# A change to a kernel

A Trainium2 kernel in raw Bass. Each change is traced through the code before it is run; then its result is given, and at the end why.

## The inputs

From the reference program:

~~~python
D_MODEL = 1024
BATCH = 1
SEQ = 256
DEPTH = 2
CHUNK = 64
MEM_LEN = 256
Q_BLOCK = 128
N_MIXERS = 2
DA_HEADS = 6
DA_HEAD_DIM = 64
DA_WIDTH = DA_HEADS * 2 * DA_HEAD_DIM
HG_HEADS = 6
HG_KEY_DIM = 128
HG_VAL_DIM = 128
HG_KEY_WIDTH = HG_HEADS * HG_KEY_DIM
HG_VAL_WIDTH = HG_HEADS * HG_VAL_DIM
MEM_HEADS = 4
MEM_HEAD_DIM = 64
MEM_WIDTH = MEM_HEADS * MEM_HEAD_DIM
MIX_WIDTH = DA_WIDTH + MEM_WIDTH
D_FF_DENSE = 2816
N_EXPERTS = 8
TOP_K = 2
D_FF_EXPERT = 3584
EPS = 1e-6
MASK_VALUE = -1e30
N_A = (DEPTH + 1) // 2
N_B = DEPTH // 2
F32 = jnp.float32
RET_HEADS = 4
RET_DK = 256
RET_DV = 512
RET_CHUNK = 128
MLA_HEADS = 8
MLA_NOPE = 128
MLA_ROPE = 64
MLA_V = 128
MLA_Q_RANK = 256
MLA_KV_RANK = 256
ATTN_Q_BLOCK = 128
MOBA_HEADS = 16
MOBA_DH = D_MODEL // MOBA_HEADS
MOBA_BLOCK = 256
MOBA_TOPK = 3
MOBA_Q_CHUNK = 32
ROPE_THETA = 10000.0
LN_EPS = 1e-5
RMS_EPS = 1e-6
NEG = -1e30
DN_ALPHA = (2.0 * DEPTH) ** 0.25
DN_BETA = (8.0 * DEPTH) ** -0.25
N_ODD = DEPTH // 2
def setup_inputs(seed=0):
    out = dict(first_inputs(seed))
    for name, value in second_inputs(seed + 1).items():
        if name != "x":
            out[name + "_2"] = value
    for name, value in third_inputs(seed + 2).items():
        if name != "x":
            out[name + "_3"] = value
    return out
def setup_inputs(seed=0):
    import zlib
    import numpy as np
    out = dict(_drawn_inputs(seed))
    spreads = {}
    factors = {'a_mem_norm': 8.0,
     'b_out_norm': 3.324,
     'b_mem_norm': 8.0,
     'q_norm_even_2': 8.0,
     'kv_norm_even_2': 8.0,
     'norm_post_3': 2.958,
     'mlstm_conv_b_3': 2.692}
    for name, (base, spread) in spreads.items():
        noise = np.random.default_rng([zlib.crc32(name.encode()), seed]).standard_normal(out[name].shape)
        drawn = base * np.exp(spread * noise) if base else spread * noise
        out[name] = __import__('jax').numpy.asarray(drawn.astype(out[name].dtype))
    for name, factor in factors.items():
        out[name] = (out[name] * factor).astype(out[name].dtype)
    return out
~~~

## The kernel

This version passes the check below. Parts that the changes do not touch are left out, as marked.

~~~python
from contextlib import ExitStack, contextmanager
import numpy as np
import concourse.bass as bass
from concourse import mybir
F32 = mybir.dt.float32
F32R = mybir.dt.float32r
I32 = mybir.dt.int32
U32 = mybir.dt.uint32
ACT = mybir.ActivationFunctionType
ALU = mybir.AluOpType
AX_X = mybir.AxisListType.X
ds = bass.ds
P = 128
S = 256
TT = S // P
# ... lines 16 to 18 left out
SLOT = 4096
# ... lines 20 to 23 left out
def constant_arrays():
# ... lines 25 to 52 left out
    pair = np.zeros((P, P))
    for i in range(0, P, 2):
        pair[i, i + 1], pair[i + 1, i] = -1.0, 1.0
# ... lines 56 to 59 left out
    c["pair_rot"], c["half_rot"] = pair.T, half.T
# ... lines 61 to 66 left out
    end = np.arange(n_cmp) * 16 + 31
# ... lines 68 to 72 left out
    rows, at = [], {}
    def add(key, name, offset, n):
        at[key] = sum(r[2] for r in rows)
# ... lines 76 to 98 left out
        self.eng, self.sem, self.n = eng, sem, 0
# ... lines 100 to 106 left out
    def sem(self, name):
        s = self.stack.enter_context(self.nc.semaphore(name, num=self.sems[self.n]))
        self.n += 1
        return s
# ... lines 111 to 125 left out
def run(kind, w, c0, src, evict, on="act", count=1, width=512, nk=DC, k0=0, acc=1, n=S, tiles=TT,
        rows=P, loads=None, bias=None, pieces=None, source=None, halves=None):
    half = nk // 2
    def whole(p):
        def part(a, b):
            rows = w[(k0 + a) * P:(k0 + b) * P, :].rearrange("(k p) c -> p k c", p=P)
            cols = c0 + p * width
            return (lambda slot: slot[:, a * width:b * width].rearrange("p (k c) -> p k c", k=b - a),
                    rows[:, :, ds(cols, width)])
# ... lines 135 to 141 left out
    r.parts = (2 if width >= 2 * P else 1) if r.split else 0
    r.per_turn = SLOTS
    w_ = width // max(r.parts, 1)
    grid = lambda slot: slot[:, 0:nk * width].rearrange("p (k c) -> p k c", k=nk)
    r.by_rows = r.split and kind == "T" and r.parts == 2
# ... lines 147 to 165 left out
class Stream:
# ... lines 167 to 172 left out
        self.at = 0
    def add(self, runs):
        self.jobs.append(runs)
        self.starts.append(len(self.flat))
        for r in runs:
# ... lines 178 to 180 left out
            self.halves += r.count * r.parts
            self.pairs += r.count * (r.parts == 2)
    def place(self, r, i, j):
# ... lines 184 to 190 left out
        m.bank, m.before = group % SLOTS, i + group // SLOTS
        m.halves = i * (per * r.parts) + (r.halves + j * r.parts)
        m.pairs = i * (per * (r.parts == 2)) + (r.pairs + j * (r.parts == 2))
# ... lines 194 to 215 left out
        end = min(nxt + SLOTS, len(self.flat))
# ... lines 217 to 220 left out
    def round_weights(self, act, m, halves=(0, 1)):
        k = self.k
        for h in halves[0:m.r.parts]:
            if h == 0:
                act.wait_ge(k.panel_loaded[m.slot], (m.uses + 1) * 32)
            if h == 0 and m.r.parts == 2:
# ... lines 227 to 230 left out
            b = h + 2 - m.r.parts
            src = m.r.part_view(k.ring[:, m.slot, :], m.j, h)
            k.nc.scalar.activation(self.part(k.w_hi, b, m), src, ACT.Copy).then_inc(k.hi_ready, 1)
    def rest_of_weights(self, dve, m, halves=(0, 1)):
        k = self.k
        for h in halves[0:m.r.parts]:
            dve.wait_ge(k.hi_ready, m.halves + (h + 1))
            b = h + 2 - m.r.parts
            src = m.r.part_view(k.ring[:, m.slot, :], m.j, h)
            k.nc.vector.tensor_tensor(self.part(k.w_lo, b, m), src, self.part(k.w_hi, b, m).bitcast(F32),
                                      ALU.subtract).then_inc(k.lo_ready, 1)
# ... lines 242 to 252 left out
    def begins_early(self, i):
        return 0 < i < len(self.jobs) and self.jobs[i][0].parts == 2 and self.jobs[i][0].kind != "routed"
# ... lines 255 to 288 left out
    def products(self, pe, m, by_chunk=False):
# ... lines 290 to 297 left out
        for h in range(max(r.parts, 1)):
            kind = r.kinds[h]
            if r.split:
                pe.wait_ge(k.lo_ready, m.halves + (h + 1))
                b = h + 2 - r.parts
                w_hi, w_lo = self.part(k.w_hi, b, m), self.part(k.w_lo, b, m)
                passes = ((w_hi, src[0]), (w_hi, src[1]), (w_lo, src[0])) if kind in ("F", "R") else \
                    ((w_hi, src[0]), (w_lo, src[0]), (w_hi, src[1]))
            else:
                passes = ((k.ring[:, m.slot, 0:nk * width].rearrange("p (k c) -> p k c", k=nk), src),)
            for o in range(width // P if kind == "F" else r.tiles):
# ... lines 309 to 322 left out
                for c in range(nk):
# ... lines 324 to 327 left out
                    for i, (w, x) in enumerate(passes):
                        if r.kind == "R":
                            lhs, rhs = (k.w_hi, k.w_lo)[i // 2][:, 1, c * width:c * width + P], x[:, c, :]
# ... lines 331 to 340 left out
            if h == 0 and r.parts == 2:
                last.then_inc(k.first_half_used, 1)
        last.then_inc(k.panel_used, 1)
    def stage(self, name, side=None, extra=(), source=(), features=None, norm=False, heads=None,
# ... lines 345 to 352 left out
        with stage(k, name) as st:
# ... lines 354 to 372 left out
            def quads(q):
                return [(i, slice(4 * i, min(4 * i + 4, source[q][0].shape[1]))) for i in range(2)]
# ... lines 375 to 379 left out
            def low_parts(q):
                values, high, low = source[q]
                for i, at in quads(q):
                    if at.start < values.shape[1]:
                        nc.vector.wait_ge(source_high, 2 * q + i + 1)
                        nc.vector.tensor_tensor(low[:, at, :], values[:, at, :], high[:, at, :].bitcast(F32),
                                                ALU.subtract).then_inc(self.source_split, 1)
# ... lines 387 to 396 left out
            def _(pe):
# ... lines 398 to 404 left out
                for r in runs:
                    if not beside and not features:
                        self.each(pe, r, lambda m: self.products(pe, m))
                        continue
                    for p in range(r.count):
                        self.products(pe, self.place(r, 0, p), by_chunk=features and r is runs[0] and p == 0)
                        if not beside:
                            continue
# ... lines 413 to 476 left out
        at = x[:, :, ds(p * 512, 512)]
# ... lines 478 to 481 left out
def column(k, key, c=0):
    return k.cols[:, COL[key] + c:COL[key] + c + 1]
def features_of(k, st, banks, x, out, gain=None, shift=None):
# ... lines 485 to 489 left out
    def pair(c):
        return 2 * (c // 2) + 2
# ... lines 492 to 501 left out
    def high(c):
        if shifts_first(c):
            if c % 2:
                return
            nc.scalar.wait_ge(turned, pair(c))
# ... lines 507 to 512 left out
        nc.scalar.wait_ge(turned, pair(c))
# ... lines 514 to 518 left out
    def low(c):
        hi = out[0][:, c, :].bitcast(F32)
        nc.vector.wait_ge(high_ready, pair(c))
        if gain is not None and shift is None:
            nc.vector.scalar_tensor_tensor(out[1][:, c, :], chunk(c), gain(c), hi, ALU.mult,
                                           ALU.subtract).then_inc(split, 1)
# ... lines 525 to 531 left out
        nc.vector.tensor_tensor(out[1][:, c, :], chunk(c), hi, ALU.subtract).then_inc(split, 1)
    low_shifted = st.sem("low_shifted") if shift else None
    return turn, high, low, split
def layer_scales(k, st, halves, w_gain, w_bias, moments=True):
# ... lines 536 to 548 left out
    def normalise():
# ... lines 550 to 555 left out
        for t in range(TT):
            nc.vector.scalar_tensor_tensor(x[:, t, :], x[:, t, :], k.moments[:, t, 0:1], k.rows[:, 0, :], ALU.subtract,
# ... lines 558 to 577 left out
    free = [b for b in range(2 * SLOTS + 2) if b // 2 != bank][0:2 * TT]
# ... lines 579 to 602 left out
def scales_of(k, st, eps=1e-6):
# ... lines 604 to 669 left out
def normed_features(k, name, x, out, gain=None, shift=None, eps=1e-6, second=None, zeros=None):
    nc = k.nc
    with stage(k, name) as st:
# ... lines 673 to 708 left out
        def _(dve):
# ... lines 710 to 721 left out
            for c in range(DC):
                dve.wait_ge(high_ready, c // 2 + 1)
                low, hi = out[1][:, c, :], out[0][:, c, :].bitcast(F32)
                if second:
                    nc.vector.scalar_tensor_tensor(second[0][1][:, c, :], chunk(c), second[1](c),
                                                   second[0][0][:, c, :].bitcast(F32), ALU.mult, ALU.subtract)
                if gain is None:
                    nc.vector.tensor_tensor(low, chunk(c), hi, ALU.subtract)
                elif shift is None:
                    nc.vector.scalar_tensor_tensor(low, chunk(c), gain(c), hi, ALU.mult, ALU.subtract)
                else:
                    o(nc.vector.tensor_scalar(chunk(c), chunk(c), gain(c), shift(c), ALU.mult, ALU.add))
                    nc.vector.tensor_tensor(low, chunk(c), hi, ALU.subtract)
# ... lines 735 to 744 left out
def feature_norm(k, name, x, heads, per, out, tmp, eps, pieces, center=False, gain=None, one_gain=None, shift=None,
                 gate=None):
    nc = k.nc
    with stage(k, name) as st:
# ... lines 749 to 809 left out
        def _(dve):
# ... lines 811 to 841 left out
            for s in range(n + 1):
                if s < n and center:
                    dve.wait_ge(sums_ready, s + 1)
                    nc.vector.tensor_tensor(of(x, s), of(x, s), spread(sums(0, s), s), ALU.subtract).then_inc(centred, 1)
# ... lines 846 to 853 left out
def head_steps(k, st, parts, gain, tmp, gate=None):
    nc = k.nc
    x, hi, lo = parts
# ... lines 857 to 859 left out
    free = 2 * next(b for b in range(SLOTS) if b not in taken)
# ... lines 861 to 864 left out
    pair = lambda y, p: y[:, 2 * p:2 * p + 2, :].rearrange("p h n -> p (h n)")
# ... lines 866 to 869 left out
    def squares():
        for p in range(pairs):
            nc.scalar.activation(pair(tmp, p), pair(x, p), ACT.Square).then_inc(squared, 1)
        nc.scalar.activation(pair(hi, pairs), pair(x, pairs), ACT.Copy).then_inc(high_ready, 1)
        nc.scalar.wait_ge(sums_ready, 1)
        nc.scalar.activation(root, k.ps[0:rows, 6, 0:P], ACT.Sqrt, bias=k.eps_cols[0:rows, 0:1]).then_inc(root_ready, 1)
    def high():
        for p in range(pairs):
            nc.scalar.wait_ge(normed, p + 1)
            nc.scalar.activation(pair(hi, p), pair(x, p), ACT.Copy).then_inc(high_ready, 1)
# ... lines 880 to 899 left out
    def matrices():
# ... lines 901 to 905 left out
        if gate is not None:
            for p in range(pairs):
                nc.vector.wait_ge(squared, p + 1)
                nc.vector.scalar_tensor_tensor(pair(x, p), pair(x, p), gain, pair(gate, p), ALU.mult,
                                               ALU.mult).then_inc(gated, 1)
    def scale():
        nc.vector.wait_ge(root_ready, 1)
        nc.vector.reciprocal(root, root).then_inc(inverted, 1)
        for p in range(pairs):
            nc.vector.wait_ge(scale_spread, p + 1)
            if gate is not None:
                nc.vector.wait_ge(gated, p + 1)
                nc.vector.tensor_tensor(pair(x, p), pair(x, p), k.ps[:, spread_banks[p], :], ALU.mult).then_inc(normed, 1)
            else:
                nc.vector.scalar_tensor_tensor(pair(x, p), pair(x, p), gain, k.ps[:, spread_banks[p], :], ALU.mult,
                                               ALU.mult).then_inc(normed, 1)
    def low(p, last):
        nc.vector.wait_ge(high_ready, 1 if p == pairs else p + 2)
        ins = nc.vector.tensor_tensor(pair(lo, p), pair(x, p), pair(hi, p).bitcast(F32), ALU.subtract)
# ... lines 925 to 943 left out
def attention(k, name, groups, work, last_turns=0, scaled=True):
# ... lines 945 to 954 left out
    with stage(k, name) as st:
# ... lines 956 to 961 left out
        def _(pe):
            for s in range(n_units + 3):
# ... lines 964 to 972 left out
                if 2 <= s <= n_units + 1:
# ... lines 974 to 980 left out
                    for b, rows, first_token, to in u.blocks:
                        for t, at, n in sorted(u.tiles):
                            if t * P < first_token:
                                continue
# ... lines 985 to 1105 left out
def swiglu_run(w_gate_up, w_down, experts, ff):
    gu = ff // 256
    tiles = ff // P
# ... lines 1109 to 1114 left out
    def expert_loads(e, c):
        if c < gu:
            return [(lambda slot, h=h: slot.rearrange("p (k h c) -> p k h c", k=DC, h=2)[:, :, h, :],
                     g_rows[:, ds(e * DC, DC), h * ff + c * 256:h * ff + (c + 1) * 256]) for h in range(2)]
# ... lines 1119 to 1127 left out
    r.kind, r.count, r.per_turn, r.acc, r.parts = "experts", experts * per, per, 1, 2
# ... lines 1129 to 1159 left out
def swiglu(k, name, x, h_in, hidden, gated, raw, weight=None, extra=(), beside=None, features=None):
# ... lines 1161 to 1173 left out
        last = isinstance(e, int) and e == r.experts - 1
# ... lines 1175 to 1180 left out
    with stage(k, name) as st:
        silu_ready, product_ready, hidden_ready = st.sem("silu_ready"), st.sem("product_ready"), st.sem("hidden_ready")
# ... lines 1183 to 1201 left out
        def _(pe):
            for c in range(DC):
                turn(c)
            def expert(e):
                for c in range(per):
                    m = stream.place(r, e, c)
                    for h in range(2):
                        pe.wait_ge(k.lo_ready, m.halves + (h + 1))
                        w_hi, w_lo = stream.part(k.w_hi, h, m), stream.part(k.w_lo, h, m)
                        if c < gu:
                            if h == 0 and later(e, c // 2):
                                pe.wait_ge(product_ready, e * gu + (c - 1))
                            passes = ((w_hi, h_in[0]), (w_hi, h_in[1]), (w_lo, h_in[0]))
# ... lines 1215 to 1223 left out
                        else:
                            f0, rows = (c - gu) * 4, r.rows(c)
                            if h == 0:
                                pe.wait_ge(hidden_ready, e * gu + (f0 + rows) // 2)
                            passes = ((hidden[0], w_hi), (hidden[0], w_lo), (hidden[1], w_hi))
# ... lines 1229 to 1258 left out
        def _(dve):
            def expert(e):
                def panel(c):
                    if c < gu:
                        tile = lambda t: t[:, 2 * c:2 * c + 2, :].rearrange("p f n -> p (f n)")
                        dve.wait_ge(silu_ready, e * gu + (c + 1))
                        if later(e, c // 2):
                            dve.wait_ge(hidden_ready, e * gu + (c - 1))
# ... lines 1267 to 1269 left out
                        nc.vector.tensor_copy(tile(hidden[0]), raw[:, c % 2, :]).then_inc(hidden_high_ready, 1)
                        dve.wait_ge(hidden_high_ready, e * gu + (c + 1))
                        nc.vector.tensor_tensor(tile(hidden[1]), raw[:, c % 2, :], tile(hidden[0]).bitcast(F32),
                                                ALU.subtract).then_inc(hidden_ready, 1)
# ... lines 1274 to 1290 left out
            stream.first_of_next(lambda m, halves: stream.rest_of_weights(dve, m, halves))
            scales()
    stream.at += 1
EXPERTS, GATE_PANELS, DOWN_PANELS = 8, 14, 7
PANELS = GATE_PANELS + DOWN_PANELS
RANK_TILES = [2 if S * 2 // (r + 1) > P else 1 for r in range(EXPERTS)]
# ... lines 1297 to 1302 stand in the diff
    r.kind, r.count, r.per_turn, r.acc, r.parts = "routed", EXPERTS * PANELS, PANELS, 1, 2
    r.gate_up = w_gate_up.rearrange("(n p) c -> p n c", p=P)
    r.down = w_down.rearrange("(n p) c -> p n c", p=P)
    r.part_shape = lambda j: (1, SLOT // 2)
    return r
def plan_routed(k, v):
    a, pair = k.area, k.pair_part
    def one_tile(name, at, chunks):
        return pair(name, at, chunks // 2).rearrange("p c (s n) -> p (c s) n", s=2)
    v.hidden = {2: (pair("hidden_hi", 0, 28), pair("hidden_lo", 7168, 28)),
                1: (one_tile("hidden_one_hi", 0, 28), one_tile("hidden_one_lo", 3584, 28))}
    v.w_hi_more = [k.halves_at("w_hi_2", 7168), k.halves_at("w_hi_3", 11264)]
    v.w_lo_more = [k.halves_at("w_lo_2", 9216), k.halves_at("w_lo_3", 16384)]
    half = lambda pair_: tuple(x.rearrange("p c (s n) -> p (c s) n", s=2)[:, 0:DC, :] for x in pair_)
    picked_one = (one_tile("picked_one_hi", 14336, 8), one_tile("picked_one_lo", 15360, 8))
    v.picked = {1: (half(k.h), picked_one)}
# ... lines 1319 to 1326 stand in the diff
        [scratch[:, (2 * i + b) * wide:(2 * i + b + 1) * wide].rearrange("p (f n) -> p f n", f=2) for b in range(2)]
        for i in range(3))
    tokens = lambda x: x.rearrange("p c n -> p (c n)")
    v.y = {2: tuple(tokens(x[:, 20:28, :]).rearrange("p (t n) -> p t n", t=TT) for x in v.hidden[2]),
           1: tuple(tokens(x[:, 4:8, :]).rearrange("p (t n) -> p t n", t=1) for x in k.h)}
    v.gated = a(18432, 2, 512)
    v.gain_row = v.gated.rearrange("p c n -> p (c n)")
    v.one_hot, v.slots_of = a(19456, 2), pair("slots_of", 19968, 2)
    v.logit_rows = a(19456, 1)[0:EXPERTS, 0, :]
    v.slot_numbers = a(20480, 1)[:, 0, :]
    v.grid = a(20736, 8, 8)
    v.rank_of = a(20800, 8, 8)
    v.chosen, v.place, v.at, v.share = (a(20864 + 16 * i, 2, 8) for i in range(4))
    v.counts, v.ranks, v.order_f = (a(20928 + 8 * i, 1, 8)[:, 0, :] for i in range(3))
def routed_experts(k, v, x, final_gain):
# ... lines 1342 to 1346 left out
    turned_rank = lambda e: e == TURNED_RANK
    whole = lambda e: e < WHOLE_RANKS
    gathered = lambda e: e - WHOLE_RANKS
    per_panel = [1 if turned_rank(e) else RANK_TILES[e] for e in range(EXPERTS)]
# ... lines 1351 to 1355 left out
    def room(e):
        return TURNED_ROOM if turned_rank(e) else tiles(e) * P
    def picked(e):
        if whole(e):
            return k.h
        return v.turned if turned_rank(e) else v.picked[tiles(e)][e % 2]
# ... lines 1362 to 1369 left out
    def high(g, h):
        b = buffer(g, h)
        return k.w_hi[:, b, :] if b < 2 else v.w_hi_more[b - 2]
    def low(g, h):
        b = buffer(g, h)
        return k.w_lo[:, b, :] if b < 2 else v.w_lo_more[b - 2]
# ... lines 1376 to 1378 left out
        back = 2 if four(g - 2) else 1
# ... lines 1380 to 1386 left out
        g = e * PANELS + c
        if e == TWO_TILE_RANKS and c == 0:
            return [g + 1, g + 2]
        return [g + ahead_of(e)] if g + ahead_of(e) < panels else []
    with stage(k, "experts") as st:
# ... lines 1392 to 1397 stand in the diff
        transposed, hidden_high, hidden_ready = st.sem("transposed"), st.sem("hidden_high"), st.sem("hidden_ready")
        y_high, y_ready, returned, added = st.sem("y_high"), st.sem("y_ready"), st.sem("returned"), st.sem("added")
        final_loaded = st.sem("final_loaded")
        x_complete, squares_summed = st.sem("x_complete"), st.sem("squares_summed")
        root_ready, scale_ready = st.sem("root_ready"), st.sem("scale_ready")
# ... lines 1403 to 1410 left out
        def _(sp):
            sp.wait_ge(order_ready, 1)
            for e in range(EXPERTS):
                expert = sp.value_load(k.order[0:1, e:e + 1], min_val=0, max_val=EXPERTS - 1)
                for c in range(PANELS):
# ... lines 1416 to 1423 left out
                    for h in range(2):
                        cols = slice(h * (SLOT // 2), (h + 1) * (SLOT // 2))
                        sp.dma_start(k.ring[:, m.slot, cols].unsqueeze(1),
                                     src[:, :, cols]).then_inc(k.panel_loaded[m.slot], 16)
# ... lines 1428 to 1433 left out
        def _(pe):
            def pick(e):
                n = room(e)
                pe.wait_ge(one_hot_ready, gathered(e) + 1)
                if turned_rank(e - 1):
                    pe.wait_ge(hidden_ready, e * GATE_PANELS)
                for i, (d0, d1) in enumerate(fills(e)):
# ... lines 1441 to 1443 left out
                    for d in range(d0, d1):
                        for t in range(TT):
                            last = nc.tensor.matmul(k.ps[:, i % 3, (d - d0) * n:(d - d0 + 1) * n],
                                                    k.xn[:, t, d * P:(d + 1) * P], v.one_hot[:, t, 0:n],
                                                    start=(t == 0), stop=(t == TT - 1))
                    last.then_inc(picks_made, 1)
            def give_back(e):
                n = tiles(e)
                pe.wait_ge(y_ready, gathered(e) + 1)
# ... lines 1453 to 1455 left out
                            for i, y in enumerate(v.y[n]):
                                last = nc.tensor.matmul(k.ps[:, 4 + 2 * t + d, :],
                                                        v.slots_of[:, s, t * P:(t + 1) * P],
                                                        y[:, s, d * 512:(d + 1) * 512], start=(s == 0 and i == 0),
                                                        stop=(s == n - 1 and i == 1))
                last.then_inc(returned, 1)
# ... lines 1462 to 1467 stand in the diff
                    for t in range(TT):
                        last = nc.tensor.transpose(k.ps[:, 3, s * S + t * P:s * S + (t + 1) * P],
                                                   v.one_hot[:, t, s * P:(s + 1) * P], k.ident[:, :])
                last.then_inc(turned, 1)
            def turn_hidden(e, c):
                n = tiles(e)
                pe.wait_ge(product_ready, unit(e, c, n))
                if c == 0 and not whole(e):
                    pe.wait_ge(slots_ready, gathered(e) + 1)
                elif e or c:
                    pe.wait_ge(hidden_ready, e * GATE_PANELS + c)
# ... lines 1479 to 1484 left out
            def gate_up_turned(e, c):
# ... lines 1486 to 1488 left out
                if c == 0:
                    pe.wait_ge(hidden_ready, e * GATE_PANELS)
# ... lines 1491 to 1496 left out
                for h in range(2):
                    w_hi, w_lo = (w.rearrange("p (k n) -> p k n", k=4) for w in (high(g, h), low(g, h)))
                    pe.wait_ge(k.hi_ready, r.halves + 2 * g + h + 1)
                    for b in range(4):
                        for kk in range(4):
                            nc.tensor.matmul(k.ps[:, banks + b, 0:2 * TURNED_ROOM], w_hi[:, kk, b * P:(b + 1) * P],
                                             v.turned_both[:, 4 * h + kk, :, :], start=(h == 0 and kk == 0), stop=False)
                    pe.wait_ge(k.lo_ready, r.halves + 2 * g + h + 1)
                    for b in range(4):
                        for kk in range(4):
                            last = nc.tensor.matmul(k.ps[:, banks + b, 0:TURNED_ROOM], w_lo[:, kk, b * P:(b + 1) * P],
                                                    x_hi[:, 4 * h + kk, :], start=False, stop=(h == 1 and kk == 3))
                    last.then_inc(k.first_half_used if h == 0 else k.panel_used, 1)
            def gate_up(e, c):
                g, n = e * PANELS + c, tiles(e)
                x_hi, x_lo = picked(e)
                for h in range(2):
                    if h or e != TWO_TILE_RANKS or c != 1:
                        pe.wait_ge(k.lo_ready, r.halves + 2 * g + h + 1)
                    w_hi, w_lo = (w.rearrange("p (k n) -> p k n", k=4) for w in (high(g, h), low(g, h)))
                    for t in range(n):
# ... lines 1518 to 1523 left out
                        for kk in range(4):
                            at = slice(t * P, (t + 1) * P)
                            for i, (xs, w) in enumerate(((x_hi, w_hi), (x_hi, w_lo), (x_lo, w_hi))):
# ... lines 1527 to 1530 left out
            def down(e, c):
                g, n, f0 = e * PANELS + c, tiles(e), 4 * (c - GATE_PANELS)
                pe.wait_ge(hidden_ready, e * GATE_PANELS + f0 // 2 + 2)
                if c == GATE_PANELS and turned_rank(e):
# ... lines 1535 to 1537 left out
                hidden = v.hidden_turned if turned_rank(e) else v.hidden[n]
                for h in range(2):
                    pe.wait_ge(k.lo_ready, r.halves + 2 * g + h + 1)
                    w_hi, w_lo = (w.rearrange("p (f n) -> p f n", f=2) for w in (high(g, h), low(g, h)))
                    for ff in range(2):
                        f = f0 + 2 * h + ff
# ... lines 1544 to 1549 stand in the diff
                                    last = nc.tensor.matmul(k.ps[0:rows, 4 + 2 * t + d, :], xs[:, f, at], w[:, ff, cols],
                                                            start=(f == 0 and i == 0),
                                                            stop=(f == 4 * DOWN_PANELS - 1 and i == 2))
                    last.then_inc(k.first_half_used if h == 0 else k.panel_used, 1)
            turn_identity(k, 22, 7)
            pe.wait_ge(chosen_ready, 1)
# ... lines 1556 to 1562 left out
            for e in range(EXPERTS):
                if not whole(e):
                    pe.wait_ge(picked_ready, fills_before(e + 1))
                for c in range(GATE_PANELS):
                    if turned_rank(e):
# ... lines 1568 to 1572 left out
                    if turned_rank(e):
                        continue
# ... lines 1575 to 1578 left out
                for c in range(GATE_PANELS, PANELS):
                    down(e, c)
                    if c == GATE_PANELS and turned_rank(e):
# ... lines 1582 to 1590 left out
        def _(act):
            def split(g, h):
# ... lines 1593 to 1596 left out
                if g == TWO_TILE_RANKS * PANELS + 1:
                    if h == 0:
                        act.wait_ge(k.panel_used, r.first + TWO_TILE_RANKS * PANELS)
                    else:
                        act.wait_ge(returned, gathered(TWO_TILE_RANKS))
# ... lines 1602 to 1609 left out
            def hidden_parts(e, c):
                n = tiles(e)
                if turned_rank(e):
                    act.wait_ge(product_ready, unit(e, c, 1))
                    nc.scalar.activation(v.hidden_turned[0][:, 2 * c:2 * c + 2, :], v.products[c % 2],
# ... lines 1615 to 1617 left out
                nc.scalar.activation(v.hidden[n][0][:, 2 * c:2 * c + 2, :],
                                     k.ps[:, 3, 0:2 * n * P].rearrange("p (c n) -> p c n", c=2),
                                     ACT.Copy).then_inc(hidden_high, 1)
            def low_sums(e, c):
                act.wait_ge(k.panel_used, r.first + e * PANELS + c + 1)
                for b, out in ((0, v.gate_sums[c % 2]), (2, v.up_sums[c % 2])):
                    at = turned_banks(c) + b
                    nc.scalar.activation(out, k.ps[:, at:at + 2, TURNED_ROOM:2 * TURNED_ROOM],
                                         ACT.Copy).then_inc(low_copied, 1)
            def silu(e, c):
                if turned_rank(e):
                    act.wait_ge(gate_summed, c + 1)
                    nc.scalar.activation(v.gated[:, c % 2, 0:2 * TURNED_ROOM].rearrange("p (f n) -> p f n", f=2),
# ... lines 1631 to 1651 left out
            for e in range(EXPERTS):
                for c in range(PANELS):
# ... lines 1654 to 1661 left out
                    if c < GATE_PANELS and not turned_rank(e) and len(todo) < 2:
# ... lines 1663 to 1665 left out
                    if c == 0 and turned_rank(e):
# ... lines 1667 to 1669 left out
                    if c < GATE_PANELS and turned_rank(e):
# ... lines 1671 to 1673 left out
                    if c == (GATE_PANELS if turned_rank(e) else 0) and not whole(e):
                        act.wait_ge(turned, gathered(e) + 1)
# ... lines 1676 to 1693 left out
        def _(dve):
            o = Order(dve, dve_order)
            def split(g, h):
                dve.wait_ge(k.hi_ready, r.halves + 2 * g + h + 1)
                nc.vector.tensor_tensor(low(g, h), raw(g, h), high(g, h).bitcast(F32),
                                        ALU.subtract).then_inc(k.lo_ready, 1)
            def mark(e):
                if gathered(e) > 0:
                    dve.wait_ge(slots_ready, gathered(e))
                for t in range(TT):
# ... lines 1704 to 1709 stand in the diff
                for i, (d0, d1) in enumerate(fills(e)):
                    dve.wait_ge(picked_high, fills_before(e) + i + 1)
                    nc.vector.tensor_tensor(lo[:, d0:d1, :],
                                            k.ps[:, i % 3, 0:(d1 - d0) * n].rearrange("p (c n) -> p c n", n=n),
                                            hi[:, d0:d1, :].bitcast(F32), ALU.subtract).then_inc(picked_ready, 1)
            def sums(e, c):
                parts = ((v.gate_sums[c % 2], gate_summed), (v.up_sums[c % 2], up_summed))
                for i, (out, done) in enumerate(parts):
                    at = turned_banks(c) + 2 * i
                    dve.wait_ge(low_copied, 2 * c + i + 1)
                    nc.vector.tensor_tensor(out, k.ps[:, at:at + 2, 0:TURNED_ROOM], out, ALU.add).then_inc(done, 1)
            def product(e, c):
                if turned_rank(e):
                    dve.wait_ge(up_summed, c + 1)
                    dve.wait_ge(silu_ready, unit(e, c, 1))
                    at = v.gated[:, c % 2, 0:2 * TURNED_ROOM].rearrange("p (f n) -> p f n", f=2)
                    nc.vector.tensor_tensor(v.products[c % 2], at, v.up_sums[c % 2], ALU.mult).then_inc(product_ready, 1)
# ... lines 1727 to 1729 left out
                    at = v.gated[:, c % 2, t * S:(t + 1) * S]
                    dve.wait_ge(silu_ready, u + 1)
                    nc.vector.tensor_tensor(at, at, k.ps[:, u % 3, S:2 * S], ALU.mult).then_inc(product_ready, 1)
            def hidden_parts(e, c):
                n = tiles(e)
                dve.wait_ge(hidden_high, e * GATE_PANELS + c + 1)
                if turned_rank(e):
                    hi, lo = (x[:, 2 * c:2 * c + 2, :] for x in v.hidden_turned)
                    nc.vector.tensor_tensor(lo, v.products[c % 2], hi.bitcast(F32), ALU.subtract).then_inc(hidden_ready, 1)
                    return
                nc.vector.tensor_tensor(v.hidden[n][1][:, 2 * c:2 * c + 2, :],
                                        k.ps[:, 3, 0:2 * n * P].rearrange("p (c n) -> p c n", c=2),
                                        v.hidden[n][0][:, 2 * c:2 * c + 2, :].bitcast(F32),
                                        ALU.subtract).then_inc(hidden_ready, 1)
            def y_parts(e):
                n = tiles(e)
                dve.wait_ge(y_high, gathered(e) + 1)
                for s in range(n):
                    last = nc.vector.tensor_tensor(v.y[n][1][:, s, :],
                                                   k.ps[:, 4 + 2 * s:6 + 2 * s, :].rearrange("p b n -> p (b n)"),
                                                   v.y[n][0][:, s, :].bitcast(F32), ALU.subtract)
                last.then_inc(y_ready, 1)
            def add(e):
                if whole(e):
                    dve.wait_ge(k.panel_used, r.first + (e + 1) * PANELS)
                else:
                    dve.wait_ge(returned, gathered(e) + 1)
# ... lines 1757 to 1781 left out
            o(nc.vector.tensor_tensor(w[:, :, 0], top[:, :, 1], top[:, :, 0], ALU.subtract))
            nc.vector.tensor_copy(w[:, :, 3], w[:, :, 0]).then_inc(exp_ready, 1)
            for t in range(TT):
                o(nc.vector.tensor_scalar(v.chosen[:, t, :], k.experts, index_f[:, t, 0:1], None, ALU.is_equal))
                o(nc.vector.tensor_scalar(second[:, t, :], k.experts, index_f[:, t, 1:2], None, ALU.is_equal))
            nc.vector.tensor_tensor(v.chosen, v.chosen, second, ALU.add).then_inc(chosen_ready, 1)
            dve.wait_ge(places_ready, 1)
            o(nc.vector.scalar_tensor_tensor(v.counts, k.ps[:, 0, 16:24], 8.0, k.experts, ALU.mult, ALU.subtract))
# ... lines 1790 to 1793 left out
            o(nc.vector.tensor_tensor(v.rank_of, by_column(v.ranks), by_row(k.experts), ALU.is_equal))
# ... lines 1795 to 1801 left out
            o(nc.vector.tensor_scalar(v.at, v.at, 1.0, None, ALU.subtract))
# ... lines 1803 to 1806 left out
            for t in range(TT):
                o(nc.vector.tensor_scalar(k.expert_weights[:, t, :], k.experts, index_f[:, t, 0:1], w[:, t, 0:1],
                                          ALU.is_equal, ALU.mult))
# ... lines 1810 to 1815 left out
            for e in range(EXPERTS):
                for c in range(PANELS):
# ... lines 1818 to 1825 left out
                    if c < GATE_PANELS and not turned_rank(e) and len(todo) < 2:
# ... lines 1827 to 1829 left out
                    if c == 0 and turned_rank(e):
# ... lines 1831 to 1835 left out
                    if c < GATE_PANELS and turned_rank(e):
# ... lines 1837 to 1911 left out
def setup(k, w, c, v):
# ... lines 1913 to 1929 left out
    with stage(k, "setup") as st:
# ... lines 1931 to 1995 left out
        def _(dve):
# ... lines 1997 to 2017 left out
            o(nc.vector.tensor_tensor(k.neg_lam[:, 0:1], k.small[:, 3:4], k.small[:, 2:3], ALU.subtract))
            o(nc.vector.tensor_scalar(k.neg_lam[:, 0:1], k.neg_lam[:, 0:1], LAM_INIT, None, ALU.subtract))
# ... lines 2020 to 2026 left out
            nc.vector.tensor_copy(k.cols[:, 0:512], k.ps[:, 6, :])
            o(nc.vector.tensor_copy(k.cols[:, 512:640], k.ps[:, 7, 0:P]))
            at = COL["a_subln"]
            nc.vector.tensor_scalar(k.cols[:, at:at + 1], k.cols[:, at:at + 1], 1.0 - LAM_INIT, None,
                                    ALU.mult).then_inc(columns_ready, 1)
            dve.wait_ge(columns_ready, 1)
            for c in range(DC):
                dve.wait_ge(mem_high, 2 * c + 2)
                nc.vector.scalar_tensor_tensor(low_a[:, c, :], chunk(c), gain_a(c), high_a[:, c, :].bitcast(F32),
                                               ALU.mult, ALU.subtract)
                nc.vector.scalar_tensor_tensor(low_b[:, c, :], chunk(c), gain_b(c), high_b[:, c, :].bitcast(F32),
                                               ALU.mult, ALU.subtract).then_inc(chunk_read, 1)
# ... lines 2039 to 2047 left out
def hgrn_gates(k, v):
    nc = k.nc
    with stage(k, "hgrn_gates") as st:
# ... lines 2051 to 2078 left out
        def _(dve):
            o = Order(dve, ada_order)
            dve.wait_ge(ada_summed, 1)
            o(nc.vector.tensor_tensor(ada, k.ps[:, 6, 0:24], k.cols[:, COL["shift"]:COL["shift"] + 24], ALU.add))
            nc.vector.scalar_tensor_tensor(ada[:, 8:16], ada[:, 8:16], 1.0,
                                           k.cols[:, COL["norm_pre_3"]:COL["norm_pre_3"] + 8], ALU.add, ALU.mult)
# ... lines 2085 to 2088 left out
            nc.vector.scalar_tensor_tensor(v.log_f.rearrange("p t n -> p (t n)"), fz, 0.0, t1, ALU.min,
                                           ALU.subtract)
# ... lines 2091 to 2196 left out
def block1(k, w, c, v):
# ... lines 2198 to 2223 left out
    s.stage("router", features=(k.x, k.h, lambda i: column(k, "moe_norm", i)),
            side=lambda st: router_steps(k, st, v, k.x, v.gain_row), extra=[(v.slot_numbers, c["slots"])])
# ... lines 2226 to 2237 left out
def plan_block2(k, w):
# ... lines 2239 to 2262 left out
    def split(w_, head, lo, hi, heads):
        return grouped_loads(w_, 2, heads, hi - lo, lambda rows, p: rows.rearrange("p (h c) -> p h c", c=head)[
            :, heads * p:heads * (p + 1), lo:hi])
# ... lines 2266 to 2272 left out
    hi, lo = k.pair_part("cat_even_hi", 0, 24), k.pair_part("cat_even_lo", 12288, 24)
    eight = lambda x, q: x[:, 8 * q:8 * q + 8, :]
    v.cat_parts = [(eight(v.cat, q), eight(hi, q), eight(lo, q)) for q in range(3)]
# ... lines 2276 to 2286 left out
def rotation_tables(k, st, w, v):
# ... lines 2288 to 2307 left out
    def turns():
        o(nc.vector.tensor_scalar(cos, angle, 1.0 / two_pi, None, ALU.mult))
        o(nc.vector.tensor_scalar(cos, cos, magic, None, ALU.add))
        o(nc.vector.tensor_scalar(cos, cos, magic, None, ALU.subtract))
# ... lines 2312 to 2325 left out
def rotation(k, st, pieces, partner, cos, sin, turned, first, tables_ready=None):
# ... lines 2327 to 2403 left out
def retention_norm(k, st, v, latent_root_ready):
# ... lines 2405 to 2426 left out
    def centre(h):
        nc.vector.wait_ge(sums_ready, h + 1)
        nc.vector.tensor_tensor(head(v.cat, h), head(v.cat, h), spread(k.ps[:, 7, 0:S]), ALU.subtract).then_inc(centred, 1)
# ... lines 2430 to 2457 left out
    end = first + RET_HEADS + 1
# ... lines 2459 to 2558 left out
def plan_block3(k, w):
# ... lines 2560 to 2576 left out
    v.w2, v.hidden, v.hidden_tok = a(19904, 4, P), a(20416, 4, 2 * N_CMP), k.xn[:, 0:1, 0:512]
# ... lines 2578 to 2582 left out
    def biased(key, first):
        return lambda c: k.cols[:, ds(COL[key] + first + c, 1)]
# ... lines 2585 to 2620 left out
    s.add([run("F", w["w_branch_3"][b], 0, pair[1:], gated(b), on="dve", count=2, pieces=lambda p, b=b: b)
           for b, pair in enumerate(v.branches)])
# ... lines 2623 to 2632 left out
    steps, at = {}, 0
# ... lines 2634 to 2638 left out
def causal_conv(k, st, x_pad, out, taps, key, work, rounds, counts, bias=None, ready=None):
# ... lines 2640 to 2671 left out
def decay_steps(k, st, v):
# ... lines 2673 to 2685 left out
    def forget():
        nc.vector.wait_ge(logs_ready, 1)
        nc.vector.scalar_tensor_tensor(th(lf), f.f_gate, 0.0, th(f.pos), ALU.min, ALU.subtract).then_inc(lf_ready, 1)
# ... lines 2689 to 2693 left out
    def differences():
        nc.vector.wait_ge(sums_ready, 1)
        dve_in_turn(nc.vector.tensor_copy(f_sum, k.ps[:, 6, 0:8]))
        dve_in_turn(nc.vector.tensor_tensor(th(a), f.i_gate, th(f_sum), ALU.subtract))
# ... lines 2698 to 2713 left out
    def stabilisers():
# ... lines 2715 to 2717 left out
        nc.vector.tensor_tensor(ht(neg_stab), ht(neg_m), f_ht, ALU.subtract)
    return {"pe": {5: [sums], 7: [rows]}, "act": {3: [logs]},
            "dve": {4: [forget], 6: [differences], 11: [lambda: maxima(0), lambda: maxima(2), stabilisers]}}
def mlstm(k, v):
    nc, f = k.nc, lstm_fields(k, v)
    den, pos, neg_stab, neg_m = f.den, f.pos, f.neg_stab, f.neg_m
    with stage(k, "mlstm") as st:
# ... lines 2725 to 2769 left out
        def _(dve):
            o = Order(dve, dve_order)
            for h in range(LSTM_HEADS):
                dve.wait_ge(scores_ready, h + 1)
                dve.wait_ge(exp_done, h + 1)
                at = slice(2 * h, 2 * h + 2)
# ... lines 2776 to 2808 left out
def conformer_conv(k, st, v, u_pad, work, counts, ready=None):
# ... lines 2810 to 2812 left out
def wide_norm(k, st, x, heads, per, out, tmp, gain, gate, shift=None, eps=1e-5):
# ... lines 2814 to 2818 left out
    cols = heads * S
    first = 6 if cols > 512 else 7
    root = k.norm_row[:, 0:cols]
# ... lines 2822 to 2824 left out
    def all_of(first_bank):
        if cols > 512:
            return k.ps[:, first_bank:first_bank + 2, :].rearrange("p b n -> p (b n)")
        return k.ps[:, first_bank, 0:cols]
# ... lines 2829 to 2844 left out
    def centre():
        nc.vector.wait_ge(sums_ready, 1)
        nc.vector.tensor_tensor(by_head(x), by_head(x), spread(all_of(6)), ALU.subtract).then_inc(centred, 1)
# ... lines 2848 to 2878 left out
    def gate_silu():
        for half in range(2):
            at = slice(4 * half, 4 * half + 4)
# ... lines 2882 to 2885 left out
def glu_steps(k, st, v):
# ... lines 2887 to 2891 left out
    def multiply(p):
# ... lines 2893 to 2895 left out
        at = slice(4 * p, 4 * p + 4)
# ... lines 2897 to 2904 left out
def sparse_steps(k, st, v):
# ... lines 2906 to 2911 left out
    def blocks(j):
        if j == 0:
            k.nc.vector.wait_ge(k.group_read[keys.bank], keys.before + 1)
        pe_ = k.cols[:, COL["pe"] + 32 * j:COL["pe"] + 32 * j + 32].unsqueeze(2)
# ... lines 2916 to 2939 left out
def compressed_keys(k, v):
    nc = k.nc
    with stage(k, "compressed_keys") as st:
        ready, turned, hidden_ready = st.sem("ready"), st.sem("turned"), st.sem("hidden_ready")
        @st.block.tensor
        def _(pe):
# ... lines 2946 to 2950 left out
            pe.wait_ge(hidden_ready, 1)
            for c in range(2):
                last = nc.tensor.matmul(k.ps[:, 0, 0:2 * N_CMP], v.w2[:, c, :], v.hidden[:, c, :], start=(c == 0),
                                        stop=(c == 1))
            last.then_inc(ready, 1)
            for g in range(NSA_GROUPS):
                for c in range(2):
                    last = nc.tensor.matmul(k.ps[0:N_CMP, 1, g * P:(g + 1) * P],
                                            v.hidden[:, 2 + c, g * N_CMP:(g + 1) * N_CMP], v.w2[:, 2 + c, :],
# ... lines 2960 to 2962 left out
        def _(dve):
            dve.wait_ge(turned, 1)
            nc.vector.tensor_copy(v.hidden.rearrange("p c n -> p (c n)"),
                                  k.ps[:, 2, 0:8 * N_CMP]).then_inc(hidden_ready, 1)
# ... lines 2967 to 2979 left out
        to, what = (v.mg[:, 8 * c + 4 * p:8 * c + 4 * p + 4, :] for c in (0, b))
# ... lines 2981 to 2999 left out
def gated_end(k, st, v, out):
# ... lines 3001 to 3007 left out
    free, = [b for b in range(SLOTS) if b not in taken]
# ... lines 3009 to 3018 left out
    def gain(half):
        evicted(nc.vector, half)
        at = slice(half * 512, (half + 1) * 512)
# ... lines 3022 to 3075 left out
def build(nc, w, c, out, parts=(1, 2, 3)):
# ... lines 3077 to 3081 left out
    k.w_hi, k.w_lo = sb("w_hi", [P, 2, SLOT // 2], F32R), sb("w_lo", [P, 2, SLOT // 2], F32R)
# ... lines 3083 to 3096 left out
    k.cols, k.rows = sb("cols", [P, 640]), k.xn
# ... lines 3098 to 3109 left out
    k.ps = nc.alloc_psum_tensor("ps", [P, 8, 512], F32)
# ... lines 3111 to 3166 left out
~~~

## The check

Each version is built for the chip and then run in the instruction-level simulator with its race detector on. The run must end, and the outputs must be finite and agree with the reference within bounds. A version can fail by a data race, a semaphore race, a deadlock, NaN or inf, wrong values, a read of memory that it has not written, or a refusal by the build. The simulator fills memory that was never written with NaN and refuses most reads of bytes that still belong to an earlier tile.

## Change 1, to the kernel above

~~~diff
--- before.py
+++ after.py
@@ -1297,6 +1297,7 @@
 TWO_TILE_RANKS = sum(n == 2 for n in RANK_TILES)
 TURNED_RANK = TWO_TILE_RANKS - 1
 TURNED_ROOM = S * 2 // (TURNED_RANK + 1)
+REST = TURNED_ROOM - P
 WHOLE_RANKS = TURNED_RANK
 def routed_run(w_gate_up, w_down):
     r = Fields()
@@ -1319,8 +1320,9 @@
     both = pair("picked_both", 14336, 16)[:, :, 0:TURNED_ROOM]
     v.turned = (both[:, 0:DC, :], both[:, DC:2 * DC, :])
     v.turned_both = both.rearrange("p (h c) n -> p c h n", h=2)
-    packed = lambda x: x.rearrange("p c n -> p (c n)")[:, 0:28 * TURNED_ROOM].rearrange("p (c n) -> p c n", c=28)
-    v.hidden_turned = (packed(pair("hidden_turned_hi", 0, 19)), packed(pair("hidden_turned_lo", 4864, 19)))
+    parts = pair("hidden_turned", 0, 38).rearrange("p (h c) n -> p h (c n)", h=2)[:, :, 0:28 * TURNED_ROOM]
+    v.hidden_turned_both = parts.rearrange("p h (c n) -> p c h n", c=28)
+    v.hidden_turned = (v.hidden_turned_both[:, :, 0, :], v.hidden_turned_both[:, :, 1, :])
     scratch = a(9728, 1, 12 * TURNED_ROOM)[:, 0, :]
     wide = 2 * TURNED_ROOM
     v.gate_sums, v.up_sums, v.products = (
@@ -1392,6 +1394,7 @@
         dve_order, exp_ready, exps_done = st.sem("dve_order"), st.sem("exp_ready"), st.sem("exps_done")
         chosen_ready, places_ready, order_ready = st.sem("chosen_ready"), st.sem("places_ready"), st.sem("order_ready")
         one_hot_ready, picks_made = st.sem("one_hot_ready"), st.sem("picks_made")
+        rest_marked = st.sem("rest_marked")
         picked_high, picked_ready = st.sem("picked_high"), st.sem("picked_ready")
         turned, slots_ready = st.sem("turned"), st.sem("slots_ready")
         silu_ready, product_ready = st.sem("silu_ready"), st.sem("product_ready")
@@ -1462,6 +1465,7 @@
             def turn_one_hot(e):
                 if turned_rank(e):
                     pe.wait_ge(up_summed, GATE_PANELS)
+                    pe.wait_ge(rest_marked, 1)
                 elif e > 0:
                     pe.wait_ge(hidden_ready, e * GATE_PANELS)
                 for s in range(tiles(e)):
@@ -1544,6 +1548,15 @@
                         for t in range(n):
                             at = slice(t * P, min((t + 1) * P, room(e)))
                             rows = at.stop - at.start
+                            if turned_rank(e) and t == 1:
+                                for d in range(2):
+                                    cols = slice(d * 512, (d + 1) * 512)
+                                    nc.tensor.matmul(k.ps[0:2 * REST, 6 + d, :],
+                                                     v.hidden_turned_both[:, f, :, P:TURNED_ROOM], w_hi[:, ff, cols],
+                                                     start=(f == 0), stop=False)
+                                    last = nc.tensor.matmul(k.ps[0:REST, 6 + d, :], hidden[0][:, f, at],
+                                                            w_lo[:, ff, cols], start=False, stop=(f == 27))
+                                continue
                             for d in range(2):
                                 cols = slice(d * 512, (d + 1) * 512)
                                 for i, (xs, w) in enumerate(((hidden[0], w_hi), (hidden[0], w_lo), (hidden[1], w_hi))):
@@ -1704,6 +1717,13 @@
                     last = nc.vector.tensor_scalar(v.one_hot[:, t, 0:tiles(e) * P], v.slot_numbers[:, 0:tiles(e) * P],
                                                    v.at[:, t, e:e + 1], None, ALU.is_equal)
                 last.then_inc(one_hot_ready, 1)
+                if turned_rank(e):
+                    dve.wait_ge(one_hot_ready, gathered(e) + 1)
+                    for t in range(TT):
+                        last = nc.vector.tensor_scalar(v.one_hot[:, t, TURNED_ROOM:TURNED_ROOM + REST],
+                                                       v.slot_numbers[:, P:TURNED_ROOM], v.at[:, t, e:e + 1], None,
+                                                       ALU.is_equal)
+                    last.then_inc(rest_marked, 1)
             def pick(e):
                 n = room(e)
                 hi, lo = picked(e)
~~~

### Trace

**1. The diff, hunk by hunk.**
- `REST = TURNED_ROOM - P`: a new constant.
- `plan_routed`: one tensor `hidden_turned` of 38 chunks at offset 0 replaces two of 19 chunks at 0 and 4864. New view `v.hidden_turned_both`; `v.hidden_turned` becomes two slices of it.
- Semaphore `rest_marked` is added to the stage.
- `turn_one_hot`: PE gains `pe.wait_ge(rest_marked, 1)`.
- `down`: for the turned rank at `t == 1`, two matmuls per `d` replace three, into PSUM banks 6 and 7, partitions 0:2*REST and 0:REST.
- `mark`: DVE rewrites one_hot columns `TURNED_ROOM:TURNED_ROOM + REST`, then increments `rest_marked`.

**2. Constants.** `RANK_TILES` is 2 while 512 // (r+1) > 128: r=0 gives 512, r=1 gives 256, r=2 gives 170, r=3 gives 128, which is not above. So `TWO_TILE_RANKS` = 3, `TURNED_RANK` = 2, `TURNED_ROOM` = 170, `REST` = 42, `WHOLE_RANKS` = 2. Then `2 * REST` = 84, at most 128 partitions, and `gathered(2)` = 0.

**3. Do the hidden views keep their bytes?** A chunk is 256 columns: 38 chunks are 9728, where `scratch = a(9728, ...)` begins. Split by h, each half is 4864 columns, cut to 28 * 170 = 4760. The high half starts at 0 and the low half at 4864, as the two old tensors did. `v.hidden_turned[0]` is [128, 28, 170] with chunk step 170, the old packed shape. ACT's write to `v.hidden_turned[0][:, 2 * c:2 * c + 2, :]` and DVE's `hi, lo = (x[:, 2 * c:2 * c + 2, :] for x in v.hidden_turned)` land as before. No growth in space.

**4. Are high and low ready for the joint read?** `down` waits `pe.wait_ge(hidden_ready, e * GATE_PANELS + f0 // 2 + 2)`. At c = 14, f0 = 0, the value is 28 + 2 = 30: panels 0 and 1, chunks 0 to 3. At c = 17, f0 = 12, it is 36: chunks up to 15. At c = 20, f0 = 24, it is 42: chunks 24 to 27. `hidden_ready` rises after the low write, which itself waited on `hidden_high`. The read names only chunk f in both halves, columns 128:170, so later panels still being written touch other bytes. Closed by that wait.

**5. Is the stationary operand legal?** `v.hidden_turned_both[:, f, :, P:TURNED_ROOM]` is [128, 2, 42], with steps 4864 and 1. Its free count, 84, matches the output partitions. Partitions come from dim 0, and the later step stays inside the partition. The Trainium skill's SBUF page describes an operand as a start address with step/count pairs and a 16-bit step; 4864 fits below 32768. That page also measured TensorE stationary reads with an extra later step (bfloat16). The moving operand `v.turned_both[:, 4 * h + kk, :, :]` already has such a form, but it is not stationary, so it does not settle the builder's check. A refusal remains a small open risk; no printed rule forbids the form.

**6. Do the accumulation bits hold?** At f = 0, d = 0, the first matmul writes partitions 0:84 of bank 6 with `start=True`. By the PSUM page of the Trainium skill this clears the bank's bits on the quadrants written, three of them, then overwrites and sets bits for all 512 columns. The second writes 0:42 with `start=False`: bits are set, so it adds. Partitions 42:63 of quadrant 1 keep their data. For d = 1 the same happens in bank 7. At f = 1 through 27 both matmuls add, and only f = 0 starts. No other group starts in banks 6 or 7 in between: `t == 0` writes banks 4 and 5.

No matmul that writes rows 42:84 carries a stop. Is that a fault? On this chip `last_mm` has no effect. The page's rule that `last_mm` does not change the bits closes it for the data.

**7. What sum stands in the rows?** Rows 0:42 hold high·w_hi + high·w_lo for slots 128..169. Rows 42:84 hold low·w_hi for the same slots, since h is the outer dim of the stationary operand. All three products are present once. They must still be added across rows, which rests on the one-hot.

**8. One-hot columns.** `mark(2)` first writes 0:256 by comparing slot numbers. The added pass writes columns 170:212 from `v.slot_numbers[:, P:TURNED_ROOM]`, 42 values against 42 columns, ending at 212, inside 256. Column 128+i and column 170+i then mark the same slot 128+i. The transpose with s = 1 takes columns 128:256, so `slots_of` rows 0:42 and 42:84 are the two copies, exactly matching the rows in step 7. Rows 84:128 are slots 212..255: the third largest of counts that total 512 is at most 170, so these are zero.

**9. Does the return use those rows?** `y_parts` reads `k.ps[:, 4 + 2 * s:6 + 2 * s, :]` over all 128 partitions and writes both y rows fully; the ACT copy is left out, but `v.y[n][0][:, s, :]` is read over all partitions. `give_back` contracts `v.slots_of[:, s, ...]` with `y[:, s, ...]` over all 128 partitions. Rows 42:84 are therefore added to the same token. Could rows 84:128 be NaN? They were equally unwritten by `down` when only 42 rows were, and they meet zero weights. Banks 6 and 7 received all 128 partitions and all 512 columns from the t = 1 products of ranks 0 and 1, so the bytes are written and finite.

**10. Order of the added DVE writes.** The pass overlaps the earlier 0:256 write at 170:212. Between them stands `dve.wait_ge(one_hot_ready, gathered(e) + 1)`, value 1, raised by the t = 1 write; DVE is strict FIFO, so the t = 0 write is done too. PE's `pick(2)` may run as soon as `one_hot_ready` is 1, but it reads `v.one_hot[:, t, 0:n]` with n = 170, ending at column 169: disjoint from 170:212.

PE's transpose reads 128:256, after `pe.wait_ge(rest_marked, 1)`. The increment sits on the t = 1 write and covers both. The next overwrite, `mark(3)`, waits `slots_ready` at 1; ACT's work for those slots waits for `turned`, which the transposes raise. Ordered.

**11. Can the new wait hang or be met twice?** `rest_marked` has one increment, at e = 2, by DVE, after a wait on a value DVE itself has just raised. The wait in `turn_one_hot` follows one on `up_summed` at 14, later in the DVE work than the marking that feeds the picks. No cycle. Semaphore numbers come from `self.sems`; its length is left out, so exhaustion cannot be judged.

**12. Bank reuse by wider rows.** Rows 42:84 of banks 6 and 7 are newly written. Earlier readers such as `low_sums` and `sums` read all partitions, so they already overlapped rows 0:42. The bank waits at `if c == GATE_PANELS and turned_rank(e):` are left out; they release whole instructions, not rows. At the end, `last` is the t = 1, d = 1 w_lo matmul, and MATMULs complete in order, so `panel_used` still covers every read of the weights.

**13. Weighing.** The riskiest new access is the joint stationary read with its 84-row output. Its data is closed by the `hidden_ready` wait and the column match in step 8. The remaining doubts are a builder's refusal of the three-dimensional stationary operand and a short semaphore list; neither is shown. The forecast is a pass.

Verdict before the run: it passes the check (chance of passing: 81 in 100).

### Result

The version was refused by the build.

~~~text
AssertionError: matmul: the stationary operand (lhsT) lowers to [[9728, 128], [4864, 2], [1, 42]], which must be a [K, M] pattern with exactly one free dimension (got 3 dims including the partition dim); slice or rearrange lhsT so its free dims merge (the compiler back end: "RHS AP can only have one free dimension")
  line 2246, in block1: routed_experts(k, v, k.x, w["final_norm"].flatten().partition_broadcast(P))
  line 1436, in routed_experts: @st.block.tensor
  line 1593, in _: down(e, c)
  line 1554, in down: nc.tensor.matmul(k.ps[0:2 * REST, 6 + d, :],
~~~

## Why change 1 failed

Another version passed the same check. Against the failing version:

~~~diff
--- before.py
+++ after.py
@@ -1320,9 +1320,10 @@
     both = pair("picked_both", 14336, 16)[:, :, 0:TURNED_ROOM]
     v.turned = (both[:, 0:DC, :], both[:, DC:2 * DC, :])
     v.turned_both = both.rearrange("p (h c) n -> p c h n", h=2)
-    parts = pair("hidden_turned", 0, 38).rearrange("p (h c) n -> p h (c n)", h=2)[:, :, 0:28 * TURNED_ROOM]
-    v.hidden_turned_both = parts.rearrange("p h (c n) -> p c h n", c=28)
-    v.hidden_turned = (v.hidden_turned_both[:, :, 0, :], v.hidden_turned_both[:, :, 1, :])
+    both_parts = pair("hidden_turned", 0, 38).rearrange("p c n -> p (c n)")[:, 0:56 * TURNED_ROOM]
+    both_parts = both_parts.rearrange("p (c n) -> p c n", c=28)
+    v.hidden_turned = (both_parts[:, :, 0:TURNED_ROOM], both_parts[:, :, TURNED_ROOM + REST:2 * TURNED_ROOM])
+    v.hidden_rest = both_parts[:, :, P:P + 2 * REST]
     scratch = a(9728, 1, 12 * TURNED_ROOM)[:, 0, :]
     wide = 2 * TURNED_ROOM
     v.gate_sums, v.up_sums, v.products = (
@@ -1551,11 +1552,15 @@
                             if turned_rank(e) and t == 1:
                                 for d in range(2):
                                     cols = slice(d * 512, (d + 1) * 512)
-                                    nc.tensor.matmul(k.ps[0:2 * REST, 6 + d, :],
-                                                     v.hidden_turned_both[:, f, :, P:TURNED_ROOM], w_hi[:, ff, cols],
-                                                     start=(f == 0), stop=False)
-                                    last = nc.tensor.matmul(k.ps[0:REST, 6 + d, :], hidden[0][:, f, at],
-                                                            w_lo[:, ff, cols], start=False, stop=(f == 27))
+                                    y = k.ps[:, 6 + d, :]
+                                    both = lambda: nc.tensor.matmul(y[0:2 * REST, :], v.hidden_rest[:, f, :],
+                                                                    w_hi[:, ff, cols], start=(f == 0), stop=(f == 27))
+                                    if f == 0:
+                                        both()
+                                    last = nc.tensor.matmul(y[0:REST, :], hidden[0][:, f, at], w_lo[:, ff, cols],
+                                                            start=False, stop=False)
+                                    if f > 0:
+                                        last = both()
                                 continue
                             for d in range(2):
                                 cols = slice(d * 512, (d + 1) * 512)
@@ -1755,7 +1760,10 @@
                 dve.wait_ge(hidden_high, e * GATE_PANELS + c + 1)
                 if turned_rank(e):
                     hi, lo = (x[:, 2 * c:2 * c + 2, :] for x in v.hidden_turned)
-                    nc.vector.tensor_tensor(lo, v.products[c % 2], hi.bitcast(F32), ALU.subtract).then_inc(hidden_ready, 1)
+                    rest = v.hidden_rest[:, 2 * c:2 * c + 2, REST:2 * REST]
+                    nc.vector.tensor_tensor(lo, v.products[c % 2][:, :, 0:P], hi[:, :, 0:P].bitcast(F32), ALU.subtract)
+                    nc.vector.tensor_tensor(rest, v.products[c % 2][:, :, P:TURNED_ROOM],
+                                            hi[:, :, P:TURNED_ROOM].bitcast(F32), ALU.subtract).then_inc(hidden_ready, 1)
                     return
                 nc.vector.tensor_tensor(v.hidden[n][1][:, 2 * c:2 * c + 2, :],
                                         k.ps[:, 3, 0:2 * n * P].rearrange("p (c n) -> p c n", c=2),
~~~

The build refuses the stationary operand of the first added matmul in `down`: `v.hidden_turned_both[:, f, :, P:TURNED_ROOM]`. `TURNED_ROOM` is 170 and `REST` is 42. The change's view splits 38 chunks of 256 columns into two halves, so high and low of one chunk lie 4864 columns apart. After dim 0, `[9728, 128]`, the slice therefore has `[4864, 2]` and `[1, 42]`. These two would merge only if the outer step equalled 42. The message states the deciding rule: lhsT must have exactly one free dimension.

The repair interleaves the halves. Each chunk becomes 340 columns: high in 0:170, the low rest in 170:212, the first 128 low values in 212:340. `v.hidden_rest = both_parts[:, :, P:P + 2 * REST]` is then 84 adjacent columns, 128:212, with step 1. The matmul reads `v.hidden_rest[:, f, :]`. The DVE writes the low part in two pieces to match. The footprint is 28 * 340 = 9520 columns, inside the 9728. This cures the cause: the operand really is one run, with the same values in the same order.

The repair also moves the stop to the 84-row matmul, issued last for `f > 0`. Whether the old stop flags would have been refused is not run.

The SBUF page reports stationary reads with a later step of one row measured on trn2. It does not print how many free dimensions those operands had, so it does not speak against this rule.

On a chip. The build refuses this version, so no program exists and nothing reaches a chip.

The trace in hindsight. Step 5 reached the right operand, wrote its pattern correctly ("[128, 2, 42], with steps 4864 and 1") and then let it through: "no printed rule forbids the form". It took a fitting 16-bit step and a measured chip read as making a refusal only a small risk, though neither speaks to the number of free dimensions the builder accepts. The moving operand `v.turned_both[:, 4 * h + kk, :, :]` was rightly called no precedent, yet no stationary precedent was sought. The printed stationary operands, such as `w_hi[:, kk, b * P:(b + 1) * P]`, `xs[:, f, at]` and `k.xn[:, t, d * P:(d + 1) * P]`, each leave one free dimension. The tensor-engine page also describes a fast weight load by a single step between columns. Both are hints; the rule itself appears only in the message.

Step 13 then ranked this doubt below a pass. Step 6's missing stop on rows 42:84 was closed for the data only; the passing version does stop those rows at `f == 27`. The other recounted numbers hold: 170, 42, 84, 9728, waits 30, 36 and 42.

To carry over. When a change feeds a matmul a new stationary slice, write its lowered step/count pairs and check that everything after the partition dim merges into one; a two-dim form on the moving side is no precedent for lhsT.
